# A change to a kernel

A Trainium2 kernel in Tile. Each change is traced through the code before it is run; then its result is given, and at the end why.

## The inputs

From the reference program:

~~~python
D_MODEL = 1024
BATCH = 1
SEQ = 2048
DEPTH = 1
D_INNER = D_MODEL
M_WIDTH = D_INNER // 2
M_HEADS = 4
M_HEAD_DIM = M_WIDTH // M_HEADS
H_WIDTH = D_INNER - M_WIDTH
H_GROUPS = 8
HYENA_ORDER = 2
N_DIR = 2
CHUNK = 128
FILTER_EMB = 33
FILTER_HIDDEN = 64
N_SIN = 3
DECAY_TARGET = 1e-2
FAST_DECAY_PCT = 0.3
SLOW_DECAY_PCT = 1.5
D_FF = 4 * D_MODEL
N_GATE = 2 * N_DIR * M_HEADS
EPS = 1e-6
OFF_MQ = 0
OFF_MK = OFF_MQ + M_WIDTH
OFF_HV = OFF_MK + M_WIDTH
OFF_HX1 = OFF_HV + H_WIDTH
OFF_HX2 = OFF_HX1 + H_WIDTH
N_CONV = OFF_HX2 + H_WIDTH
OFF_MV = N_CONV
OFF_MO = OFF_MV + M_WIDTH
OFF_GATE = OFF_MO + M_WIDTH
N_IN = OFF_GATE + N_GATE
kernel_name = "hybrid_mlstm_hyena_sandwich_block"
_drawn_inputs = setup_inputs
def setup_inputs(seed: int = 0) -> dict:
    key = jax.random.key(seed)
    ks = jax.random.split(key, 32)
    f32 = jnp.float32
    nrm = lambda k, shape, scale: jax.random.normal(k, shape, f32) * scale
    gain = lambda k, n: 1.0 + 0.05 * jax.random.normal(k, (n,), f32)
    i_bias = nrm(ks[6], (M_HEADS,), 0.1)
    f_bias = jnp.linspace(3.0, 6.0, M_HEADS, dtype=f32) + nrm(ks[7], (M_HEADS,), 0.1)
    i_bias_b = nrm(ks[8], (M_HEADS,), 0.1)
    f_bias_b = jnp.linspace(3.0, 6.0, M_HEADS, dtype=f32) + nrm(ks[9], (M_HEADS,), 0.1)
    return {
        "x": jax.random.normal(ks[0], (BATCH, SEQ, D_MODEL), f32),
        "norm_mix_pre": gain(ks[1], D_MODEL),
        "norm_mix_post": gain(ks[2], D_MODEL),
        "norm_mlp_pre": gain(ks[3], D_MODEL),
        "norm_mlp_post": gain(ks[4], D_MODEL),
        "w_in": nrm(ks[5], (D_MODEL, N_IN), D_MODEL ** -0.5),
        "b_gates": jnp.concatenate([i_bias, f_bias, i_bias_b, f_bias_b]),
        "conv_w": nrm(ks[10], (3, N_CONV), 3 ** -0.5),
        "conv_b": nrm(ks[11], (N_CONV,), 0.02),
        "mlstm_norm_w": gain(ks[12], M_WIDTH),
        "hyena_norm_w": gain(ks[13], H_WIDTH),
        "filt_w1": nrm(ks[14], (FILTER_EMB, FILTER_HIDDEN), FILTER_EMB ** -0.5),
        "filt_b1": nrm(ks[15], (FILTER_HIDDEN,), 0.02),
        "filt_w2": nrm(ks[16], (FILTER_HIDDEN, FILTER_HIDDEN), FILTER_HIDDEN ** -0.5),
        "filt_b2": nrm(ks[17], (FILTER_HIDDEN,), 0.02),
        "filt_w3": nrm(ks[18], (FILTER_HIDDEN, FILTER_HIDDEN), FILTER_HIDDEN ** -0.5),
        "filt_b3": nrm(ks[19], (FILTER_HIDDEN,), 0.02),
        "filt_w4": nrm(ks[20], (FILTER_HIDDEN, N_DIR * HYENA_ORDER * H_WIDTH), FILTER_HIDDEN ** -0.5),
        "filt_freq": 1.0 + 0.05 * jax.random.normal(ks[21], (N_SIN, FILTER_HIDDEN), f32),
        "filt_bias": nrm(ks[22], (HYENA_ORDER, H_WIDTH), 0.1),
        "w_out": nrm(ks[23], (D_INNER, D_MODEL), D_INNER ** -0.5),
        "w_mlp_in": nrm(ks[24], (D_MODEL, D_FF), D_MODEL ** -0.5),
        "w_mlp_out": nrm(ks[25], (D_FF, D_MODEL), D_FF ** -0.5),
    }
def setup_inputs(seed=0):
    import zlib
    import numpy as np
    out = dict(_drawn_inputs(seed))
    spreads = {}
    factors = {'filt_bias': 3.608}
    for name, (base, spread) in spreads.items():
        noise = np.random.default_rng([zlib.crc32(name.encode()), seed]).standard_normal(out[name].shape)
        drawn = base * np.exp(spread * noise) if base else spread * noise
        out[name] = __import__('jax').numpy.asarray(drawn.astype(out[name].dtype))
    for name, factor in factors.items():
        out[name] = (out[name] * factor).astype(out[name].dtype)
    return out
~~~

## The kernel

This version passes the check below. Parts that the changes do not touch are left out, as marked.

~~~python
import math
from contextlib import ExitStack
import numpy as np
import concourse.bass as bass
from concourse import mybir
F32 = mybir.dt.float32
F32R = mybir.dt.float32r
AF = mybir.ActivationFunctionType
ALU = mybir.AluOpType
AX = mybir.AxisListType
PSUM = bass.MemoryType.PSUM
DRAM = bass.MemoryType.DRAM
# ... lines 13 to 31 left out
def host_constants():
# ... lines 33 to 43 left out
    s1 = np.zeros((128, 2, 128))
# ... lines 45 to 49 left out
    for b in range(4):
        q, r = slice(b, 128, 4), slice(b * 32, b * 32 + 32)
        s1[q, 0, q] = re
        s1[q, 1, q] = im
# ... lines 54 to 92 left out
    out["c_s1"] = pack(s1, "s1")
# ... lines 94 to 120 left out
class Builder:
# ... lines 122 to 124 left out
    def mm3(self, ps, w, x, first, last):
        pe = self.pe
        if not isinstance(x, tuple):
            pe.matmul(ps, w, x, start=first, stop=last)
            return
        pe.matmul(ps, w[1], x[0], start=first, stop=False)
        pe.matmul(ps, w[0], x[1], start=False, stop=False)
        pe.matmul(ps, w[0], x[0], start=False, stop=last)
# ... lines 133 to 139 left out
    def operand(self, wk, src, name, bufs, eng_lo=None, eng_hi=None, tags=None):
        if name not in SPLIT:
            return src
        tags = tags or ("hi" + name, "lo" + name)
        hi, lo = (wk.tile(list(src.shape), F32R, tag=t, name=t, bufs=n) for t, n in zip(tags, bufs))
        self.split(hi, lo, src, eng_lo, eng_hi)
        return hi, lo
# ... lines 147 to 158 left out
    def parts(self, wk, src, tag, bufs, eng_hi=None, eng_lo=None):
        hi, lo = (wk.tile(list(src.shape), F32R, tag=tag, name=tag, bufs=bufs) for _ in range(2))
# ... lines 161 to 166 left out
    def skew(n, lag, early, late, cost=1.0):
        held = {}
        for i in range(n + lag):
            if i < n:
                held[i] = early(i)
            if i >= lag:
                late(i - lag, held.pop(i - lag))
            yield cost
    @staticmethod
    def drive(work, *leads):
        need = done = 0.0
        for lead in leads:
            for n in lead:
                need += n
                while done < need:
                    n = next(work, None)
# ... lines 183 to 196 left out
    def build(self):
        tc, nc = self.tc, self.nc
        with ExitStack() as c:
# ... lines 200 to 206 left out
            self.small = [cp.tile(shape, F32, name=name) for name, shape in (
                ("st", [128, 2]), ("ms", [128, 2]), ("sr", [8, 16, 2]), ("mr", [8, 17]), ("gm", [128, 1]), ("dc", [128, 1]))]
# ... lines 209 to 225 left out
            with ExitStack() as c2:
# ... lines 227 to 229 left out
                with ExitStack() as c3:
                    for i, _ in enumerate(self.normalise(c3, work)):
# ... lines 232 to 241 left out
            hy, early, late, ms = (c.enter_context(ExitStack()) for _ in range(4))
# ... lines 243 to 247 left out
            with tc.manual_schedule():
                self.drive(work, self.long_conv(hyp, hy, early))
                for _ in work:
# ... lines 251 to 266 left out
            for _ in range(6):
                next(out)
# ... lines 269 to 274 left out
            for _ in out:
# ... lines 276 to 282 left out
    def long_conv(self, pools, hy, early):
# ... lines 284 to 288 left out
        self.mh = [{} for _ in range(4)]
# ... lines 290 to 299 left out
        wk = c.enter_context(tc.tile_pool(name="kwk", bufs=2, side="right"))
        ps = c.enter_context(tc.tile_pool(name="kps", bufs=2, space=PSUM, side="right"))
        yield from self.filter_net(kp, wk, ps, consts)
        yield from self.filter_spectra(kp, wk, ps, c.enter_context(tc.tile_pool(name="kmps", bufs=1, space=PSUM, side="right")))
# ... lines 304 to 343 left out
    def filter_spectra(self, kp, wk, ps, ps2):
# ... lines 345 to 349 left out
        w4 = self.operand(kp, w4f, "w4", (1, 1))
# ... lines 351 to 363 left out
        def filt(i):
# ... lines 365 to 390 left out
            return self.operand(wk, kt, "s1k", (2, 2))
        def spread(i, x):
# ... lines 393 to 395 left out
            if o == 0:
                ew["st"] = wk.tile([128, 2, 512], F32, tag="kst", name="kst", bufs=2)
            st = ew["st"]
            act.copy(st[:, o], p2)
            if o == 1:
                self.load(self.dk.rearrange("j (b h q) o c -> b h j q o c", b=4, h=8)[g % 4][g // 4], st)
        ew = {}
        yield from self.skew(64, 2, filt, spread, 1.4)
    def norm_tile(self, wk, xt, wb, tag, bufs=2):
# ... lines 405 to 419 left out
    def normalise(self, c, conv):
        tc, io = self.tc, self.io
        act, dve = self.act, self.dve
        wk = c.enter_context(tc.tile_pool(name="nwk", bufs=2))
# ... lines 424 to 431 left out
        for p in range(9):
# ... lines 433 to 448 left out
            if p > 0:
                for i in range(2):
                    t = 2 * p - 2 + i
                    self.transpose_split(ps, xs.pop(t), *self.hn[t // 4], 128 * (t % 4), "tp", 3)
                if p % 2 == 0:
                    for _ in range(3):
                        next(conv)
# ... lines 456 to 469 left out
            return w
        return fetch, chunk, 8 // nk
    @staticmethod
    def row_block(chunks, k):
        nk = 8 // len(chunks)
        return tuple(e[:, k % nk, :] for e in chunks[k // nk])
    def hn_tile(self, t, k):
        return tuple(e[:, k, 128 * (t % 4):128 * (t % 4) + 128] for e in self.hn[t // 4])
    def convolved(self, cts, then):
        wk, hn, cw = self.pw, self.hn, self.cw
        pe, dve, act, pool = self.pe, self.dve, self.act, self.pool
        n = 4 * len(cts)
        fetched, weights, pts, ys, sts = {}, {}, {}, {}, {}
        def ahead(c, step):
            if c >= len(cts):
                next(then)
                return
            fetch, chunk, m = self.in_weights(128 * cts[c], 128)
            if step == 0:
                fetched[c] = [fetch(q) for q in range(m)]
            else:
                weights.setdefault(c, []).append(chunk(fetched[c][step - 1]))
        def of(i):
            return cts[i // 4], i % 4
        def block(i, ks):
            ct, b = of(i)
            if ks[0] == 0:
                pts[i] = self.pp.tile([128, 512], F32, tag="pp", name="pt")
            for k in ks:
                self.mm3(pts[i], self.row_block(weights[i // 4], k), (hn[b][0][:, k, :], hn[b][1][:, k, :]), k == 0, k == 7)
        def centre(i):
            ct, b = of(i)
            yc = ys[i] = wk.tile([128, 512], F32, tag="yc", name="yc", bufs=4)
            act.activation(yc, pts[i], AF.Identity, scale=cw[:, ct, 1:2], bias=cw[:, ct, 3:4])
        def sides(i):
            (ct, b), pt, yc = of(i), pts[i], ys[i]
            def add(y, at, p, src, w):
                dve.scalar_tensor_tensor(y[:, at], p[:, src], cw[:, ct, w:w + 1], y[:, at], ALU.mult, ALU.add)
            if b > 0:
                add(ys[i - 1], slice(511, 512), pt, slice(0, 1), 2)
                add(yc, slice(0, 1), pts.pop(i - 1), slice(511, 512), 0)
            add(yc, slice(1, 512), pt, slice(0, 511), 0)
            add(yc, slice(0, 511), pt, slice(1, 512), 2)
            if b == 3:
                pts.pop(i)
        def gated(i):
            if of(i)[0] < 8:
                act.activation(ys[i], ys[i], AF.Silu)
        def turn(i):
            ct, b = of(i)
            if ct < 8:
                return
            pt = sts[i] = self.pp.tile([128, 4, 128], F32, tag="ptt", name="ptt", bufs=1)
            for q in range(4):
                pe.transpose(pt[:, q, :], ys[i][:, 128 * q:128 * q + 128], self.eye)
        def stored(i):
            (ct, b), yc = of(i), ys.pop(i)
            if ct < 8:
                self.load(self.qk[ct // 4][ct % 4][:, 512 * b:512 * b + 512], yc)
                return
            which, cc = (ct - 8) // 4, 128 * (ct % 4)
            st = wk.tile([128, 520], F32, tag="vst", name="vst")[:, 0:512].rearrange("p (q c) -> p q c", q=4)
            act.copy(st, sts.pop(i))
            dst = self.vp[which].rearrange("h (b a) c -> (h b) a c", a=32)
            for e in range(2):
                pool.dma_start(dst[:, 8 * b + e:8 * b + 8:2, cc:cc + 128], st[64 * e:64 * e + 64])
        for step in range(3):
            ahead(0, step)
        for i in range(n + 3):
            live, b = i < n, i % 4
            if live:
                block(i, range(0, 3))
            if 1 <= i <= n:
                centre(i - 1)
            if i >= 3:
                turn(i - 3)
            if live and b == 1:
                ahead(i // 4 + 1, 0)
            yield 2.04 if live else next(then)
            if live:
# ... lines 550 to 562 stand in the diff
    def values_project(self):
        wk, act, dve, N = self.pw, self.act, self.dve, 260
        raws, chunks, pts, sts = {}, {}, {}, {}
        def fetch(g, q):
            raws[g, q] = self.in_weights(2560 + N * g, N)[0](q)
        def chunk(g, q):
            chunks[g, q] = self.in_weights(2560 + N * g, N)[1](raws.pop((g, q)))
        bg = self.cp_bg
        self.load(bg, self.io["b_gates"].partition_broadcast(128))
        order = (3, 0, 1, 2)
        fetch(3, 0)
        fetch(3, 1)
        yield 0.0
        for q in range(2):
            chunk(3, q)
            fetch(3, q + 2)
            yield 0.0
        chunk(3, 2)
        yield 0.0
        chunk(3, 3)
        yield 2.0
        self.gtile = wk.tile([128, 512], F32, tag="yc", name="gtile", bufs=4)
        self.gin = self.gtile[:, 0:256].rearrange("p (k c) -> p k c", k=2)
        gates = self.gates()
        def width(g):
            return 244 if g == 3 else N
        def block(g, t, ks):
            if ks[0] == 0:
                pts[g, t] = self.pp.tile([128, 512], F32, tag="pp", name="pt")[:, 0:N]
            for k in ks:
                self.mm3(pts[g, t], self.hn_tile(t, k), self.row_block([chunks[g, q] for q in range(4)], k), k == 0, k == 7)
# ... lines 594 to 601 stand in the diff
            if nv < n:
                act.activation(st[:, nv:n], pt[:, nv:n], AF.Sigmoid)
            if g == 3:
                for d in range(2):
                    c0 = 8 * d
                    dve.tensor_tensor(self.gin[:, :, 64 * d + (15 - t if d else t):64 * d + 64:16],
                                      pt[:, n + c0:n + c0 + 8].rearrange("p (k h) -> p k h", k=2),
                                      bg[:, c0:c0 + 8].rearrange("p (k h) -> p k h", k=2), ALU.add)
        def stored(g, t):
# ... lines 611 to 627 stand in the diff
                fetch(nxt, t // 11)
            if nxt != g and t == 15:
                for q in range(2):
                    chunk(nxt, q)
                    fetch(nxt, q + 2)
                yield 4.0
                for q in range(2, 4):
                    chunk(nxt, q)
# ... lines 636 to 641 stand in the diff
    def gates(self):
        io, dt = self.io, self.dt
        pe, dve, act = self.pe, self.dve, self.act
        st_d = dt([128, 2], "st_d")
        m_d = [dt([8, 16], f"m_d{i}") for i in range(2)]
        de_d = dt([128, 1], "de_d")
        free = [self.gtile[:, 256:384], self.gtile[:, 384:512]]
        for _ in range(3):
            t = self.pw.tile([128, 512], F32, tag="yc", name="gt", bufs=4)
            free += [t[:, 128 * i:128 * i + 128] for i in range(4)]
        st, ms, sr, mr, gm, dc = self.small
        rev, permt, li, lf, e, u, l1, rc, ones, bc, r, cm, mt = free[0:13]
        def bank():
            return self.pp.tile([128, 512], F32, tag="pp", name="pg").rearrange("p (q c) -> p q c", q=4)
        self.load(rev, io["c_rev"])
        self.load(permt, io["c_permt"])
        yield
        for kind, gs in enumerate((li, lf)):
            pt = bank()[:, 0, :]
            pe.matmul(pt[0:64], self.gin[:, kind, 0:64], self.eye, start=True, stop=True)
            pe.matmul(pt[64:128], self.gin[:, kind, 64:128], rev, start=True, stop=True)
            dve.tensor_copy(gs, pt)
        yield
        dve.scalar_tensor_tensor(e, lf, -1.0, lf, ALU.mult, ALU.max)
        act.activation(e, e, AF.Exp, scale=-1.0)
        dve.tensor_scalar(u, e, 1.0, None, ALU.add)
        act.activation(l1, u, AF.Ln)
        yield
        dve.reciprocal(rc, u)
        dve.tensor_scalar(u, u, -1.0, None, ALU.add)
        dve.tensor_tensor(e, e, u, ALU.subtract)
        dve.tensor_tensor(e, e, rc, ALU.mult)
        dve.tensor_tensor(l1, l1, e, ALU.add)
        dve.scalar_tensor_tensor(lf, lf, 0.0, l1, ALU.min, ALU.subtract)
        dve.memset(ones, 1.0)
        dve.tensor_tensor_scan(bc, ones, lf, 0.0, ALU.mult, ALU.add)
        dve.tensor_tensor(r, li, bc, ALU.subtract)
        dve.tensor_tensor_scan(cm, ones, r, -3.0e38, ALU.mult, ALU.max)
        dve.tensor_copy(st[:, 0:1], bc[:, 127:128])
        dve.tensor_tensor(st[:, 1:2], bc[:, 127:128], cm[:, 127:128], ALU.add)
        self.store(st_d, st)
        yield
        yield
        self.load(sr, st_d.rearrange("(a c) e -> a c e", c=16))
        yield
        dve.memset(mr[:, 0:1], 0.0)
        dve.tensor_tensor_scan(mr[:, 1:17], sr[:, :, 0], sr[:, :, 1], 0.0, ALU.add, ALU.max)
        for i in range(2):
            self.store(m_d[i], mr[:, i:i + 16])
        yield
        yield
        for i in range(2):
            self.load(ms[:, i:i + 1], m_d[i].rearrange("a c -> (a c)").unsqueeze(1))
        yield
        tmp, quant = rc, (r, e, u, l1)
        dve.tensor_scalar(mt, cm, ms[:, 0:1], None, ALU.max)
        act.activation(e, mt, AF.Exp, scale=-1.0, bias=ms[:, 0:1])
        dve.tensor_tensor(tmp, bc, mt, ALU.add)
        act.activation(u, tmp, AF.Exp, scale=-1.0)
        dve.tensor_tensor(gm, bc[:, 127:128], ms[:, 1:2], ALU.subtract)
        act.activation(l1, r, AF.Exp, bias=gm)
        dve.tensor_scalar(l1, l1, KSCALE, None, ALU.mult)
        act.activation(dc, gm, AF.Exp, bias=ms[:, 0:1])
        self.store(de_d, dc)
        yield
        yield
        self.load(self.decay, de_d.rearrange("a b -> (a b)").partition_broadcast(128))
        nat = (li, lf, ones, bc, cm)
        for i in range(5):
            pt = bank()[:, 0, :]
            pe.matmul(pt, quant[i] if i < 4 else mt, permt, start=True, stop=True)
            dve.tensor_copy(nat[i], pt)
            yield
        pt = bank()
        for i in range(4):
            pe.matmul(pt[:, i, 0:64], rev, nat[i][:, 64:128], start=True, stop=True)
            dve.tensor_copy(self.qt[:, i, 0:64], nat[i][:, 0:64])
        dve.tensor_copy(self.qt[:, :, 64:128], pt[:, :, 0:64])
        yield
        pt = bank()[:, 0, :]
# ... lines 722 to 731 left out
    def mlstm(self):
# ... lines 733 to 741 left out
        for n in range(64 + LAG):
# ... lines 743 to 747 left out
            steps = [s for s in (2 * ch - 16, 2 * ch - 15) if h < 3 and 0 <= s < 15]
            if n < 64:
                if steps:
                    self.state_step(h + 1, steps[0])
# ... lines 752 to 756 left out
            if len(steps) > 1:
                self.state_step(h + 1, steps[1])
# ... lines 759 to 773 left out
        wk, m = self.mwk if h else self.mearly, self.mh[h]
# ... lines 775 to 785 left out
        m, wk = self.mh[h], self.mearly
# ... lines 787 to 797 left out
    def state_step(self, h, step):
        m, wk, pool = self.mh[h], self.mwk, self.pool
        if step == 0:
            m["st"] = [wk.tile([128, 16, 129], F32, tag=f"st{d}", name=f"st{d}") for d in range(2)]
            pool.memset(m["st"][0][:, 0, :], 0.0)
            pool.memset(m["st"][1][:, 15, :], 0.0)
        v, sts = m["v"], m["st"]
# ... lines 805 to 808 left out
        for d in range(2):
# ... lines 810 to 812 left out
            self.dve.scalar_tensor_tensor(sts[d][:, nxt, :], sts[d][:, ch, :], self.decay[:, col:col + 1], pv[:, d, :],
                                          ALU.mult, ALU.add)
    def weights(self, h, g):
        m, wk, pool = self.mh[h], self.mwk, self.pool
# ... lines 817 to 828 left out
        m, wk, pe, act = self.mh[h], self.mwk, self.pe, self.act
# ... lines 830 to 842 left out
    def values(self, h, ch):
# ... lines 844 to 849 left out
        for d in range(2):
            pe.matmul(pa[:, d, :], qs[:, d, 128 * i:128 * i + 128], m["st"][d][:, ch, :], start=True, stop=False)
# ... lines 852 to 858 left out
        def first():
            act.activation(hs[:, i, :], pa[:, 0, 0:128], AF.Copy, scale=den[:, 0:1])
        def quotients():
            dve.scalar_tensor_tensor(hs[:, i, :], pa[:, 1, 0:128], den[:, 1:2], hs[:, i, :], ALU.mult, ALU.add)
        def stored():
            self.store(self.ym[:, 128 * h:128 * h + 128].rearrange("(c p) d -> p c d", p=128)[:, 4 * g:4 * g + 4], hs)
        work = [denominators, first, quotients] + ([None, stored] if i == 3 else [])
        self.later += [(self.now + t, f) for t, f in enumerate(work) if f]
    def hyena(self, pools):
        nc, io, tc, dt = self.nc, self.io, self.tc, self.dt
        pe, dve, act, pool = self.pe, self.dve, self.act, self.pool
        wk, ps = pools
# ... lines 871 to 890 left out
        def pair():
            return wk.tile([128, 2, 512], F32, tag="st", name="st", bufs=2)
        def short(dtype=F32):
            return wk.tile([128, 512], dtype, tag="z", name="z", bufs=4)
        def first(o, h, s1, x):
            st, dst = pair(), d1[o].rearrange("j (b h r) c -> h j b r c", b=4, h=16)[h]
            pts = []
            for r in range(2):
                pts.append(bank("p1"))
                self.mm3(pts[r], s1[r], x, True, True)
                yield
            act.copy(st[:, 0], pts[0])
            dve.tensor_copy(st[:, 1], pts[1])
            self.store(dst, st)
        x = [raw(self.tile_rows(0, h)) for h in range(4)]
        s1, y = constant("c_s1"), {0: parts(x[0])}
        self.load(self.s1i, io["c_s1i"])
        yield 8.0
        for h in range(16):
# ... lines 910 to 913 left out
            for _ in first(0, h, s1, y.pop(h)):
                yield 1.2
        for o in range(2):
            kd, rd, c2, ci, kk, zz, pu = ({} for _ in range(7))
# ... lines 918 to 928 left out
            def spectrum(j):
                pk = bank("pk")
                self.mm3(pk, c2[j], kd.pop(j), True, True)
                return pk
            def kept(j, pk):
                kk[j] = short()
                act.copy(kk[j], pk)
                if j == 0:
                    kk["n"] = pair()[64:65, 0, :]
                    act.copy(kk["n"], pk[64:65])
                    dve.memset(kk[j][64:65], 0.0)
            def product(j):
                k, p = kk.pop(j), pu.pop(j)
                z = zz[j] = short()
                dve.tensor_tensor(z[0:64], p[0:64], k[0:64], ALU.mult)
                dve.tensor_tensor(z[64:128], p[0:64], k[64:128], ALU.mult)
                dve.scalar_tensor_tensor(p[0:64], p[64:128], -1.0, k[64:128], ALU.mult, ALU.mult)
                if j == 0:
                    dve.tensor_tensor(kk["n"], p[64:65], kk["n"], ALU.mult)
                dve.tensor_tensor(p[64:128], p[64:128], k[0:64], ALU.mult)
                if j == 0:
                    dve.tensor_copy(p[64:65], kk["n"])
                dve.tensor_tensor(z, z, p, ALU.add)
            for j in range(2):
                kernel_loads(j)
                data_loads(j)
            yield 12.0
            prepare(0)
            kernel_loads(2)
            data_loads(2)
            yield 1.0
            for j in range(34):
                if j + 1 < 32:
                    prepare(j + 1)
                if j < 32:
                    pk = spectrum(j)
                    yield 1.3
                    kept(j, pk)
                if j >= 2:
                    e = j % 2
                    if e == 0:
                        so = pair()
                    pi = self.pp.tile([128, 512], F32, tag="ptt", name="pi", bufs=1)
                    pe.matmul(pi, ci.pop(j - 2), zz.pop(j - 2), start=True, stop=True)
                    yield 1.3
                if j < 32:
                    pu[j] = bank("pu")
                    self.mm3(pu[j], c2.pop(j), rd.pop(j), True, True)
                if j >= 2:
                    act.copy(so[:, e], pi)
                    if e == 1:
                        self.store(d2[o].rearrange("k (b j) c -> k b j c", b=4)[:, :, j - 3:j - 1, :], so)
                if j + 3 < 32:
                    kernel_loads(j + 3)
                    data_loads(j + 3)
                if j < 31 or j == 31:
                    ci[j] = wk.tile([128, 128], F32, tag="ci", name="ci", bufs=3)
                    self.load(ci[j], io["c_s2i"][j])
                yield 1.3
                if j < 32:
                    product(j)
            if o == 1:
                self.d2 = d2[1]
                return
            s1i, s1 = constant("c_s1i"), constant("c_s1")
            x, y, xg, zt = {}, {}, {}, {}
            def gate_loads(h):
                x[h] = [raw(d2[o][2 * h + r]) for r in range(2)]
                xg[h] = raw(self.tile_rows(1, h))
            def operand(h, r):
                if h < 16:
                    y.setdefault(h, []).append(parts(x[h][r], eng=(pool, dve)[r]))
            gate_loads(0)
            gate_loads(1)
            yield 12.0
            operand(0, 0)
            operand(0, 1)
            yield 2.0
            for h in range(17):
                if h < 16:
                    py = bank("py")
                    for r in range(2):
                        self.mm3(py, s1i[r], y[h][r], r == 0, r == 1)
                    y.pop(h)
                    yield 1.0
# ... lines 1014 to 1025 stand in the diff
        ss = wk.tile([128, 2], F32, tag=tag + "ss", name="pss")
        for e in range(2):
            junk = wk.tile([128, 512], F32, tag="junk", name="junk", bufs=1) if tmp[e] is src[e] else tmp[e]
            self.act.activation(junk, src[e], AF.Square, accum_out=ss[:, e:e + 1])
        s1 = wk.tile([128, 1], F32, tag=tag + "s1", name="ps1")
        self.dve.tensor_tensor(s1, ss[:, 0:1], ss[:, 1:2], ALU.add)
        r = self.rstd(wk, s1, D, 1, tag)
        for e in range(2):
            cs = slice(512 * e, 512 * e + 512)
            self.dve.scalar_tensor_tensor(tmp[e], src[e], r, wb[:, cs], ALU.mult, ALU.mult)
            self.pool.tensor_tensor(res[:, cs], tmp[e], res[:, cs], ALU.add)
    def rows(self, ap, h):
        return ap.rearrange("(a h b) c -> h a b c", a=32, h=16)[h]
    def tile_rows(self, i, h):
        return self.vp[i][h].rearrange("(b a) c -> a b c", a=32)
    def gate_loads(self, h, rd, xg):
        self.load(rd, self.d2[2 * h:2 * h + 2].rearrange("r p c -> p r c"))
        self.load(xg, self.tile_rows(2, h))
    def loads_ahead(self, i):
        ahead, tile = self.ahead, self.mearly.tile
        if i == 0:
            self.gate_loads(0, *ahead["gate", 0])
        elif i < 5:
            self.load(ahead[3 + i], self.io["w_out"][128 * (3 + i):128 * (4 + i), :])
        elif i == 5:
            for k, tag in ((0, "k"), (2, "q")):
                t = tile([128, 2, D], F32, tag=tag, name="wfa")
                ahead[k], ahead[k + 1] = t[:, 0], t[:, 1]
            t = tile([128, 3, 512], F32, tag="v", name="rda")
            ahead["gate", 1] = t[:, 0:2], t[:, 2]
            self.gate_loads(1, *ahead["gate", 1])
        else:
            self.load(ahead[i - 6], self.io["w_out"][128 * (i - 6):128 * (i - 5), :])
    def gated(self, wk, py, rd, xg, zt):
        for r in range(2):
            self.pe.matmul(py, self.s1i[:, r], rd[:, r, :], start=r == 0, stop=r == 1)
        self.dve.tensor_tensor(zt, py, xg, ALU.mult)
    def group_norm(self, wk, y, tmp, n):
        self.act.activation(tmp, y, AF.Square)
        ss = wk.tile([128, 512 // n], F32, tag=f"ss{n}", name="gss")
        self.dve.tensor_reduce(ss, tmp.rearrange("p (g c) -> p g c", c=n), AX.X, ALU.add)
        r = self.rstd(wk, ss, n, 512 // n, f"gr{n}")
        yg = y.rearrange("p (g c) -> p g c", c=n)
        self.pool.tensor_tensor(yg, yg, r.unsqueeze(2).to_broadcast([128, 512 // n, n]), ALU.mult)
    def turn_split(self, pt, src, y):
        pt = pt.rearrange("p (q c) -> p q c", q=4)
        for q in range(4):
            self.pe.transpose(pt[:, q, :], src[:, 128 * q:128 * q + 128], self.eye)
        self.split(y[0], y[1], pt)
    def first_gate(self, step):
        (rd, xg), y = self.ahead["gate", 0], self.ahead["y"]
        if step == 0:
            self.gated(self.op, self.mps.tile([128, 512], F32, tag="m", name="py"), rd, xg, xg)
        elif step == 1:
            self.group_norm(self.op, xg, rd[:, 0, :], 64)
        else:
            self.turn_split(self.mps.tile([128, 512], F32, tag="m", name="pty"), xg, y)
    def out_proj(self, c):
        tc, io = self.tc, self.io
        pe, dve, act, pool = self.pe, self.dve, self.act, self.pool
        wp = c.enter_context(tc.tile_pool(name="owp", bufs=1))
        wk = c.enter_context(tc.tile_pool(name="owk", bufs=2))
        ps = c.enter_context(tc.tile_pool(name="opt", bufs=3, space=PSUM, side="right"))
        pp = c.enter_context(tc.tile_pool(name="opo", bufs=3, space=PSUM, side="right"))
        wo = [wp.tile([128, 8, D], F32R, name=f"wo{e}") for e in range(2)]
        wb = wp.tile([128, D], F32, name="wbo")
        ss1 = wp.tile([128, 16], F32, name="ss1")
        r1 = wp.tile([128, 16], F32, name="r1")
        yw, ahead = self.yw, self.ahead
        def scratch(name):
            return wk.tile([128, D], F32, tag="x1", name=name, bufs=3)
        def weight(k):
            wf = ahead.pop(k)
            act.activation(wo[0][:, k, :], wf, AF.Copy, scale=yw[:, k:k + 1])
            dve.scalar_tensor_tensor(wo[1][:, k, :], wf, yw[:, k:k + 1], wo[0][:, k, :].bitcast(F32),
                                     ALU.mult, ALU.subtract)
        def gate(h):
            if h == 1:
                rd, xg = ahead.pop(("gate", 1))
            else:
# ... lines 1106 to 1108 left out
            zt = wk.tile([128, 512], F32, tag="yz", name="yz")
            self.gated(wk, ps.tile([128, 512], F32, tag="tp", name="py", bufs=3), rd, xg, zt)
            self.group_norm(wk, zt, xg, 64)
            return zt
# ... lines 1113 to 1142 left out
        def turn_out(h, xn):
# ... lines 1144 to 1158 left out
            ev = turned_even.pop(h // 2)
            b11, b21, b12, b22 = ev[:, 0:4, :], ev[:, 4:8, :], xv[:, 0:4, :], xv[:, 4:8, :]
            ta, tb = (self.cb.tile([128, 2, 4, 128], F32, tag="cb", name="tb", bufs=9) for _ in range(2))
# ... lines 1162 to 1178 left out
        yz[1] = turned(zs.pop(1), "yhz")
# ... lines 1180 to 1190 left out
        for i in range(18):
            with tc.manual_schedule(engines={mybir.EngineType.PE,mybir.EngineType.DVE,mybir.EngineType.Activation}):
                if i == 0:
# ... lines 1194 to 1196 left out
                    ym[1] = turned(ys.pop(1), "yhm")
# ... lines 1198 to 1200 left out
                if 0 < i < 15:
                    yz[i + 1] = turned(zs.pop(i + 1), "yhz")
# ... lines 1203 to 1209 left out
                if 0 < i < 15:
                    ym[i + 1] = turned(ys.pop(i + 1), "yhm")
# ... lines 1212 to 1215 left out
                if 2 <= i:
                    turn_out(i - 2, xns.pop(i - 2))
                if i < 16:
                    part(pos[i], 1, ym[i], 0)
                    xns[i] = finish(i, pos.pop(i))
            if i > 10:
                next(staged, None)
            yield
        for _ in staged:
# ... lines 1225 to 1229 left out
    def up_weights(self, s, raw, s12):
# ... lines 1231 to 1236 left out
        cbs = [[self.part_tile([128, 4, 256]) for _ in range(2)] for _ in range(2)]
        cs = [self.part_tile([128, 2, 4, 128]) for _ in range(2)]
# ... lines 1239 to 1261 left out
    def first_operands(self, scratch):
        def tile():
            return scratch("hr").rearrange("p (k c) -> p k c", k=2)
# ... lines 1265 to 1268 left out
        raw = [scratch("wr").rearrange("p (k f) -> p k f", k=4) for _ in range(2)]
        g = self.up_weights(0, raw, scratch("ws").rearrange("p (i k f) -> p i k f", i=2, k=4))
        next(g)
        yield
        self.w1_first = next(g)
        yield
    def mlp(self):
        tc, io = self.tc, self.io
        pe, dve, act, pool = self.pe, self.dve, self.act, self.pool
        with ExitStack() as c:
            hp = c.enter_context(tc.tile_pool(name="hmq", bufs=1))
            mk = self.mk = c.enter_context(tc.tile_pool(name="mmk", bufs=1))
# ... lines 1281 to 1296 left out
            for _ in down:
                pass
    def up(self, ring, next_bank, down):
# ... lines 1300 to 1304 left out
        def weights(s):
            raw = [ring((128, 4, 256), 1) for _ in range(2)]
            g = self.up_weights(s % 16, raw, ring((128, 2, 4, 128), 1))
            next(g)
# ... lines 1309 to 1318 left out
        for s in range(n):
            half, turn = s // 16, s == 15
            ga = self.ga[s % 16, half]
            gt = [ring((128, 2, 512), 0) for _ in range(2)]
            (c11, c12), (c21, c22) = [[t[:, b] for b in range(2)] for t in gt]
            for i in (1, 2, 6, 5, 7, 4, 3):
# ... lines 1325 to 1330 left out
                elif i == 2:
                    p2 = pt
                    if s + 1 < n:
                        w1 = next(nxt)
# ... lines 1335 to 1351 left out
                else:
                    add(c12, pt, c12)
                    square(c12)
                    st, s4 = ring((128, 2, 512), 0), self.mk.tile([128, 512], F32, tag="mc", name="m4")
                    add(st[:, 0], c12, c22)
                    dve.tensor_tensor(c12, c11, c12, ALU.subtract)
                    dve.tensor_tensor(st[:, 1], st[:, 0], c11, ALU.subtract)
                    dve.tensor_tensor(s4, c21, st[:, 1], ALU.subtract)
                    self.store(ga[:, 0:2, :], gt[0])
                    self.store(ga[:, 4:6, :], st)
# ... lines 1362 to 1364 left out
                if s == n - 1 and i in (2, 7):
                    next(down)
            w = w1
    def down(self, ring, next_bank):
# ... lines 1369 to 1372 left out
        steps = [(i, hs, s) for i, hs in ((1, both), (7, both), (6, both), (4, both), (2, both), (5, both), (3, (0,)), (3, (1,)))
                 for s in range(16)]
        FETCH, PREP, LAST = 5, 2, 4
        N = len(steps)
# ... lines 1377 to 1379 left out
        def fetch(n):
            i, hs, s = steps[n]
# ... lines 1382 to 1398 left out
        def prep(n):
            i, hs, s = steps[n]
            a, b = raw.pop(n)
# ... lines 1402 to 1404 left out
            else:
                if len(hs) == 2:
                    ap = [self.part_tile([128, 2, 512]) for _ in range(2)]
# ... lines 1408 to 1447 left out
        def products(n, ts):
            i, hs, s = steps[n]
# ... lines 1450 to 1468 left out
        def row(r, m):
# ... lines 1470 to 1472 left out
            last = h == 1 and b == 0
            own = []
            def square(e):
                act.activation(junk, c[e], AF.Square, accum_out=ss[:, e:e + 1])
                cs = slice(512 * e, 512 * e + 512)
                if last and e:
# ... lines 1479 to 1485 left out
            def sums():
                for e in range(2):
                    cs = slice(512 * e, 512 * e + 512)
                    dve.scalar_tensor_tensor(xts[r][:, cs], own[0] if last and e else c[e], own[-1], xts[r][:, cs],
                                             ALU.mult, ALU.add)
            def store():
                (self.load if last else self.store)(self.rows(self.out[0], r), xts[r])
            if last:
# ... lines 1494 to 1511 left out
        for n in range(N):
            if n + FETCH < N:
                raw[n + FETCH] = fetch(n + FETCH)
            if n < N - LAST:
# ... lines 1516 to 1518 left out
                parts.pop(n)
            for f in later.pop(n, ()):
                f()
            if n == N - LAST:
# ... lines 1523 to 1525 left out
                for k in range(n + 1, N + 1):
                    for f in later.pop(k, ()):
# ... lines 1528 to 1553 left out
~~~

## The check

Each version is built for the chip and then run in the instruction-level simulator with its race detector on. The run must end, and the outputs must be finite and agree with the reference within bounds. A version can fail by a data race, a semaphore race, a deadlock, NaN or inf, wrong values, a read of memory that it has not written, or a refusal by the build. The simulator fills memory that was never written with NaN and refuses most reads of bytes that still belong to an earlier tile. Tile gives a tile its slot at its first write; tiles of one tag take their slots in the order in which the code first writes them, while other ready work may be reordered; a deadlock over slots is found when the kernel is built. The race detector takes semaphore waits and drains, with what follows from them, as order. Queue order serves between TensorE's matmuls and transposes, except in the row-tile case below; on another engine it does not order a compute instruction's write after an earlier compute instruction's read, whatever the distance. It also counts as data races, when nothing orders them, two engines on one PSUM bank and 32-partition quadrant, reads included; two matmuls from different row tiles of one tiling mode into one bank and quadrant; and two Pool instructions in which different Q7 cores both read or both write the same 16 partitions, the cores being counted from each operand's start partition. A wait on an engine's compute instruction covers its earlier compute instructions. Most reads of SBUF or PSUM bytes last written under another tensor's name are refused, padding included.

## Change 1, to the kernel above

~~~diff
--- before.py
+++ after.py
@@ -550,13 +550,13 @@
                 block(i, range(3, 6))
             if 1 <= i <= n:
                 sides(i - 1)
-            if i >= 3:
-                stored(i - 3)
             if live and b > 1:
                 ahead(i // 4 + 1, b - 1)
             yield 2.04 if live else next(then)
             if live:
                 block(i, range(6, 8))
+            if i >= 3:
+                stored(i - 3)
             if 2 <= i <= n + 1:
                 gated(i - 2)
             yield 1.36 if i < n - 1 else 1.36 * live + next(then)
@@ -594,8 +594,8 @@
         def outputs(g, t):
             pt, n = pts.pop((g, t)), width(g)
             if t % 2 == 0:
-                sts[g] = wk.tile([128, 520], F32, tag="vst", name="vst").rearrange("p (u c) -> p u c", u=2)
-            st = sts[g][:, t % 2]
+                sts[g, t // 2] = wk.tile([128, 520], F32, tag="vst", name="vst").rearrange("p (u c) -> p u c", u=2)
+            st = sts[g, t // 2][:, t % 2]
             nv = 0 if g > 1 else N - 8 if g == 1 else N
             if nv:
                 dve.tensor_copy(st[:, 0:nv], pt[:, 0:nv])
@@ -611,17 +611,17 @@
             if t % 2:
                 n = width(g)
                 self.load(self.vo[128 * t - 128:128 * t + 128, N * g:N * g + n].rearrange("(u p) c -> p u c", p=128),
-                          sts[g][:, :, 0:n])
-        last, steps = None, [(g, t) for g in order for t in range(16)]
+                          sts.pop((g, t // 2))[:, :, 0:n])
+        before, last, steps = None, None, [(g, t) for g in order for t in range(16)]
         for i, (g, t) in enumerate(steps):
             block(g, t, range(0, 4))
             if last:
                 outputs(*last)
             yield 1.4
             block(g, t, range(4, 8))
-            if last:
-                stored(*last)
-            last = g, t
+            if before:
+                stored(*before)
+            before, last = last, (g, t)
             yield 1.4
             nxt = steps[min(i + 7, len(steps) - 1)][0]
             if nxt != g and t in (9, 11):
@@ -636,6 +636,7 @@
             if i >= 18 and i % 2 == 0:
                 next(gates, None)
         outputs(*last)
+        stored(*before)
         stored(*last)
         for _ in gates:
             pass
@@ -1014,12 +1015,17 @@
                     z = short()
                     dve.tensor_tensor(z, py, xg.pop(h).bitcast(F32), ALU.mult)
                 operand(h + 1, 0)
+                if h >= 1:
+                    f = first(1, h - 1, s1, zt.pop(h - 1))
+                    next(f)
+                    yield 1.0
                 if h < 16:
                     zt[h] = parts(z, short(F32R), dve)
+                operand(h + 1, 1)
                 if h >= 1:
-                    for _ in first(1, h - 1, s1, zt.pop(h - 1)):
-                        yield 1.0
-                operand(h + 1, 1)
+                    next(f)
+                    yield 1.0
+                    next(f, None)
                 if h + 2 < 16:
                     gate_loads(h + 2)
     def post(self, wk, src, wb, tmp, res, tag):
~~~

### Trace

1. Hunks in order.
 - `convolved`: `stored(i - 3)` moves past the second-last yield and past `block(i, range(6, 8))`. It touches `ys` (tag `yc`, 4 slots), `sts` (tag `ptt`, one bank) and tag `vst`.
 - `outputs`: `sts` is keyed `(g, t // 2)` instead of `g`.
 - `values_project` loop: `stored` runs on `before`, two steps behind, and pops the key. The tail adds `stored(*before)`.
 - `hyena` gate loop: `first(1, h - 1, ...)` is driven by hand. Its first matmul group precedes `zt[h] = parts(...)`, and `operand(h + 1, 1)` precedes its second group. Tags include `z` (4 slots), `st` (2) and banks `p1`.

2. `ptt` in `convolved`. At i=3, `turn(0)` writes the bank if its ct is 8 or more, and `stored(0)` later in the same trip does `act.copy(st, sts.pop(i))`. At i=4 `turn(1)` takes the one slot. Can the transpose overtake the copy? The slot is released only after the copy, which is earlier in the code, so PE waits for ACT. Of PE's work the copy itself waits only for transposes issued earlier, so no loop forms between the two. `pi` in `hyena` uses the same tag: can it be first written between `turn` and `stored`? A yield lay between them before the change and another does now. Such a `pi` would wait for ACT's copy, while ACT's next work there could be `act.copy(so[:, e], pi)`. If `turn` steps ran beside that phase, the first yield would already place `pi` there; the added yield extends the same window. A `pi` in the window would stop PE in program order, but of PE's work the copy that frees the bank needs only the finished transposes. ACT reaches it unless `act.copy(so...)` comes before `stored` in the code. The order of `cts` is left out, so this overlap is not shown.

3. `yc` in `convolved`. At i=10, `centre(9)` makes y9, with y8 and y7 live. y7 leaves at `stored(7)`, now later in the same trip. `centre(10)` at i=11 again makes three. The highest count is three of four. Data for `stored(7)`: `sides(8)` at i=9 adds the last edge column, and `gated(7)` runs at the end of i=9. Both precede `stored(7)` at i=10. `sides(9)` touches only y8 and y9. Closed.

4. The end of `convolved` interleaves with `then`. If `then` is `values_project`, its steps come as follows: three in `ahead`, the fourth at the end of i=n-1, then three per drained trip.
 - i=n: steps 5, 6, 7.
 - i=n+1: step 8 is `outputs(3, 0)`, which first writes tile W0. After step 9 comes `stored(n-2)`. Step 10 is `outputs(3, 1)`.
 - i=n+2: step 11, then step 12 is `outputs(3, 2)`, which first writes W1. Then `stored(n-1)`. Step 13 contains `stored(3, 1)`, the read of W0.
 `gtile` is first written at step 8 while y(n-2) and y(n-1) live: three `yc` tiles. That fits.

5. `vst` in that tail. If the last ct were 8 or more, `stored(n-1)` would first write a tile V2 with W0 and W1 both still unread. The default `bufs` of `self.pw` is left out, so suppose 2. Does V2's copy close a cycle? It waits for W0's `self.load(self.vo...)`, which needs only `outputs(3, 0)` and `outputs(3, 1)`, both before V2 on ACT and DVE. V2's DMA goes out by `pool.dma_start`. A cycle would need `self.load` to issue from a queue already held behind V2; its definition is left out. If the last cts are below 8 the branch `if ct < 8` returns before any `vst` tile. The printed lines show no cycle, though this place stays the weakest.

6. `values_project` steady state. Step i does `outputs(i-1)` and then `stored(i-2)`. At i=1 there is no `before`; pair 0 starts. At i=2 pair 0 is completed and `stored(3, 0)` does nothing, being even. At i=3 `outputs(3, 2)` starts pair 1, then `stored(3, 1)` pops key (3, 0). Would the old key by `g` have been overwritten? Yes, and the new `(g, t // 2)` is what keeps pair 0 reachable. At i=5 pair 2 starts, and the slot of pair 0 was given up at i=3. Two are live at most.

7. Group change: i=16 is (0, 0). It runs `outputs(3, 15)` and then `stored(3, 14)`, nothing. At i=17 `outputs(0, 0)` runs and then `stored(3, 15)` with `width(3)` = 244, columns 780 to 1023, key (3, 7). Neither reads `chunks`. `gin` is complete at i=16, before `gates` begins at i=18. Tail: i=63 stores (2, 13); after it come `outputs(2, 15)`, `stored(2, 14)` (nothing) and `stored(2, 15)`. All eight pairs of each group are written, each once.

8. Are written bytes legal for the stores? For g=1, DVE fills 0:252 and ACT fills 252:260. For g=3, ACT fills 0:244 and the DMA takes 0:244. No unwritten column is read.

9. `hyena` gate loop, generator count. `first` makes bank 0, runs `mm3`, yields; makes bank 1, runs `mm3`, yields; then copies and stores. The first `next(f)` ends after r=0, the second after r=1, and `next(f, None)` runs both copies and `self.store`. Both yields of 1.0 remain. At h=0 the guards skip `f`. At h=16, `zt.pop(15)` exists and `f` is made anew; `operand(17, ...)` does nothing.

10. `z` slots at h=1: zt[0] holds one (the `short(F32R)`), `z` for h=1 is the second, and `short(F32R)` the third. This is at the start of `parts`, before the second product reads zt[0]. Four slots suffice. At h=2 `z` is first written after zt[0]'s last matmul, in the code of h=1. Does the second product still read valid zt[0]? Its tiles are held until that read. Closed.

11. `operand(h + 1, 1)` ahead of the second product. It splits `x[h + 1][1]` on ACT and DVE, and any slots it takes come from y[h], whose readers `self.mm3(py, ...)` ran at the top of the trip. ACT and DVE therefore need no later PE work for it. The copy of `pts[1]` on DVE still follows its matmuls. Banks `p1` are requested in the old order, and each `mm3` with `True, True` starts and stops a group in its own bank, as the Trainium skill's page "PSUM — Partial Sum Buffer" asks by having the first matmul clear the bits.

12. Weighing: indices, data and slot counts close in all hunks. The riskiest new access is the first write of a `vst` tile by `stored(n-1)` while W0 waits for `stored(3, 1)`. It is closed as far as printed by W0's writers preceding it, so its DMA is ready, and perhaps avoided by `if ct < 8: ... return`. A build-time deadlock there is the leading alternative. The forecast is a pass.

Verdict before the run: it passes the check (chance of passing: 77 in 100).

### Result

The version passed the check. It also gave the right result on a Trainium2 chip.

## Why change 1 passed

A near version read memory that it had not written, or went out of bounds:

~~~text
RuntimeError: Attempt to read data for sbuf tensor vst_7011 (id: 1090) accessed memory that's potentially conflicting with
  - vst_4331 (line 531, 
~~~

From that version to this one:

~~~diff
--- before.py
+++ after.py
@@ -595,6 +595,6 @@
             pt, n = pts.pop((g, t)), width(g)
             if t % 2 == 0:
-                sts[g] = wk.tile([128, 520], F32, tag="vst", name="vst").rearrange("p (u c) -> p u c", u=2)
-            st = sts[g][:, t % 2]
+                sts[g, t // 2] = wk.tile([128, 520], F32, tag="vst", name="vst").rearrange("p (u c) -> p u c", u=2)
+            st = sts[g, t // 2][:, t % 2]
             nv = 0 if g > 1 else N - 8 if g == 1 else N
             if nv:
@@ -612,5 +612,5 @@
                 n = width(g)
                 self.load(self.vo[128 * t - 128:128 * t + 128, N * g:N * g + n].rearrange("(u p) c -> p u c", p=128),
-                          sts[g][:, :, 0:n])
+                          sts.pop((g, t // 2))[:, :, 0:n])
         before, last, steps = None, None, [(g, t) for g in order for t in range(16)]
         for i, (g, t) in enumerate(steps):
~~~

The weak place is the store that now runs two steps behind. At i=3 `outputs(3, 2)` makes the tile for pair 1, and only then does `stored(3, 1)` send pair 0. With the key `(g, t // 2)`, `sts.pop((g, t // 2))` still finds pair 0, whose two halves `outputs(3, 0)` and `outputs(3, 1)` have filled.

The near version kept the same delay but the key `g`. There `sts[g]` was rebound at i=3, so the DMA for rows of pair 0 read pair 1's tile. Its half `t % 2 == 1` was not written until i=4. Those bytes still belonged to an earlier tile of the tag. The message names `vst_7011` as read and `vst_4331` as the older owner; counting back from the hunk header, its line 531 is the `vst` tile in `stored` of `convolved`. That the failing read is the first such store, at i=3, is likely.

The deciding rule is the check's: most reads of bytes that still belong to an earlier tile are refused, this DMA's among them. Before the change `stored(*last)` ran in the same trip as `outputs(*last)`, so the key `g` still named the right tile.

Slots hold too: pair 2 starts at i=5, after pair 0 went out at i=3, so at most two pairs are live.

The trace in hindsight. The forecast was right. Step 6 decided it: it ran i=1 to i=5 and asked whether the old key would be overwritten. Step 3 is false in "`sides(8)` at i=9 adds the last edge column": 8 has b = 0, so the branch `if b > 0` is skipped and y7, the last block of its ct, is already complete after `sides(7)` at i=8. Its conclusion stands. Steps 2, 4, 5, 10 and 11 rest partly on left-out lines or a guess. The pass settles the doubts over `ptt`, `vst` slots and deadlock.

To carry over. When a store is delayed past the step that makes the next tile, check that the name it looks up still holds the tile that was filled for it. Run the first trips by hand until that name is rebound.
